# A change to a kernel

A Trainium2 kernel in raw Bass. Each change is traced through the code before it is run; then its result is given, and at the end why.

## The inputs

From the reference program:

~~~python
D_MODEL = 1024
BATCH = 1
SEQ = 512
DEPTH = 2
SSM_GROUP = 16
N_GROUPS = D_MODEL // SSM_GROUP
SSM_STATE = 64
N_HEADS = 16
HEAD_DIM = D_MODEL // N_HEADS
ATTN_DIM = N_HEADS * HEAD_DIM
D_FF = 4 * D_MODEL
Q_BLOCK = 128
N_A_LAYERS = DEPTH // 2
N_B_LAYERS = DEPTH - N_A_LAYERS
RMS_EPS = 1e-6
DT_MIN = 1e-3
DT_MAX = 1e-1
DEPTH_2 = 1
MEM_LEN = 256
DIFF_HEADS = 8
DIFF_HEAD_DIM = 64
DIFF_V_DIM = 2 * DIFF_HEAD_DIM
DIFF_QK_WIDTH = DIFF_HEADS * 2 * DIFF_HEAD_DIM
DIFF_WIDTH = DIFF_HEADS * DIFF_V_DIM
CONV_WIDTH = D_MODEL
CONV_K = 3
MEM_HEADS = 4
MEM_HEAD_DIM = 256
MEM_WIDTH = MEM_HEADS * MEM_HEAD_DIM
N_BRANCH = 3
D_FF_2 = 4 * D_MODEL
NORM_EPS = 1e-6
MASK_VALUE = -1e30
SPLIT_SIZES = (DIFF_QK_WIDTH, DIFF_QK_WIDTH, DIFF_WIDTH, 3 * CONV_WIDTH, MEM_WIDTH, N_BRANCH * D_MODEL)
SPLIT_POINTS = tuple(int(v) for v in np.cumsum(SPLIT_SIZES)[:-1])
PROJ_WIDTH = int(sum(SPLIT_SIZES))
_drawn_inputs = setup_inputs
def setup_inputs(seed=0):
    out = dict(first_inputs(seed))
    for name, value in second_inputs(seed + 1).items():
        if name != "x":
            out[name + "_2"] = value
    return out
def setup_inputs(seed=0):
    import zlib
    import numpy as np
    out = dict(_drawn_inputs(seed))
    spreads = {}
    factors = {'ssm_a_re': 64.0,
     'norm_mem_g_2': 8.0,
     'q_norm_g_2': 6.577,
     'k_norm_g_2': 6.163,
     'lam_k1_2': 2.997,
     'lam_q2_2': 24.141,
     'lam_k2_2': 64.0,
     'subln_g_2': 11.855,
     'mq_norm_g_2': 8.0,
     'mk_norm_g_2': 8.0,
     'norm_mlp_g_2': 3.802}
    for name, (base, spread) in spreads.items():
        noise = np.random.default_rng([zlib.crc32(name.encode()), seed]).standard_normal(out[name].shape)
        drawn = base * np.exp(spread * noise) if base else spread * noise
        out[name] = __import__('jax').numpy.asarray(drawn.astype(out[name].dtype))
    for name, factor in factors.items():
        out[name] = (out[name] * factor).astype(out[name].dtype)
    return out
~~~

## The kernel

This version passes the check below. Parts that the changes do not touch are left out, as marked.

~~~python
import math
from contextlib import ExitStack
import numpy as np
import concourse.bass as bass
from concourse import mybir
F32 = mybir.dt.float32
F32R = mybir.dt.float32r
ACT = mybir.ActivationFunctionType
ALU = mybir.AluOpType
AX = mybir.AxisListType
P = 128
D = 1024
L = 512
KC = D // P
TB = L // P
# ... lines 16 to 32 left out
MH = 4
ML = 256
MB = ML // P
STAGES = [("glu", 16)]
# ... lines 37 to 44 left out
FIRST, COUNT, NSLAB = {}, dict(STAGES), 0
for _n, _c in STAGES:
    FIRST[_n] = NSLAB
    NSLAB += _c
RAW = 4
# ... lines 50 to 54 left out
class Slab:
    def __init__(self, at, idx, it, body):
        self.at, self.idx, self.it, self.body = at, idx, it, body
    def done(self, d=0):
        n = self.at + d + 1
        return n if self.it is None else self.it * self.body + n
    def raw_full(self, d=0):
        n = 16 * ((self.at + d) // RAW + 1)
        return n if self.it is None else self.it * (16 * self.body // RAW) + n
    def chunk(self, per=1):
        n = self.idx // per
        return n if self.it is None else self.it * (self.body // per) + n
class Counts:
    def __init__(self):
        self.n, self.it, self.per = {}, None, {}
    def up(self, sem, by=1):
        self.n[sem] = self.n.get(sem, 0) + by
        return self.now(sem)
    def now(self, sem, d=0):
        n = self.n.get(sem, 0) + d
        return n if self.it is None or not self.per.get(sem) else self.it * self.per[sem] + n
def loop(eng, cnt, times, per):
    before = {s: cnt.n.get(s, 0) for s in per}
    with eng.Fori(0, times) as it:
        cnt.it, cnt.per = it, per
        yield it
        cnt.it, cnt.per = None, {}
# ... lines 82 to 84 left out
def slabs(eng, cnt, name, per, body=4, peel=0):
    first, count = FIRST[name], COUNT[name]
    if first + count == NSLAB:
        peel = count // body
    for s in range(min(peel * body, count)):
        yield Slab(first + s, s, None, 0)
    turns = count // body - peel
    if count % body or turns < 2:
        for s in range(peel * body, count):
            yield Slab(first + s, s, None, 0)
        return
    for it in loop(eng, cnt, turns, per):
        for s in range(body):
            yield Slab(first + peel * body + s, peel * body + s, it, body)
def two_blocks(nc, a):
    ctx = ExitStack()
    base = 16512
    KB = 1024
# ... lines 103 to 110 left out
    XH, XL = at("x_hi", P1 * KB, [KC, L], F32R), at("x_lo", (P1 + 16) * KB, [KC, L], F32R)
    AH, AL = at("a_hi", P2 * KB, [KC, L], F32R), at("a_lo", (P2 + 16) * KB, [KC, L], F32R)
    QH, QL = at("q_hi", P3 * KB, [KC, L], F32R), at("q_lo", (P3 + 16) * KB, [KC, L], F32R)
    KH, KL = at("k_hi", P4 * KB, [KC, L], F32R), at("k_lo", (P4 + 16) * KB, [KC, L], F32R)
    VH2, VL2 = at("v2_hi", P2 * KB, [TB, D], F32R), at("v2_lo", (P2 + 16) * KB, [TB, D], F32R)
    NE = TB * (TB + 1) // 2 * P
# ... lines 117 to 126 left out
    D_E = [at(f"dif_e{i}", (48 + 5 * i) * KB, [NE]) for i in range(2)]
# ... lines 128 to 131 left out
    MXH, MXL = at("mem_xh", (P2 + 8) * KB, [KC, ML], F32R), at("mem_xl", (P2 + 16) * KB, [KC, ML], F32R)
# ... lines 133 to 144 left out
    S = ss("ssm_s", G * NK * 4, [G, NK])
# ... lines 146 to 175 left out
    RB = sm("rms", [L])
    T, T2, SQ, ACC, PSQ = (sm(n, [L]) for n in ("t", "t2", "sq", "acc", "psq"))
    VAL = at("val", (P2 + 28) * KB, [L])
    ident = sm("ident", [P])
    onesd = sm("ones", [P])
    bo64 = sm("ones64", [P])
# ... lines 182 to 190 left out
    MBUF = (T, VAL, at("val2", (P2 + 24) * KB, [L]), at("val3", (P2 + 30) * KB, [L]))
# ... lines 192 to 201 left out
    with ctx:
        LIN = [pb("lin0"), pb("lin1")]
        SCP = ctx.enter_context(nc.psum_tensor("sc", [P, 2 * 512], F32))
# ... lines 205 to 223 left out
        s_used, s_evac = sem("slab_used"), sem("slab_evac")
        s_x, s_hid = sem("x_ready"), sem("hid_ready")
        s_t, s_h = sem("t_ready"), sem("h_ready")
# ... lines 227 to 230 left out
        s_sig, s_sq, s_tp = sem("sig_ready"), sem("square_ready"), sem("transposed")
# ... lines 232 to 235 left out
        s_sc, s_mx, s_e, s_p = sem("scores_done"), sem("max_ready"), sem("exp_ready"), sem("probs_ready")
# ... lines 237 to 258 left out
        def _(sp):
# ... lines 260 to 272 left out
            def z_load(h):
                sp.wait_ge(s_zd[h], 16 * CH)
                sp.dma_start(ZB[:, h * KC // ZP:(h + 1) * KC // ZP, :],
                             a["z"][h * D // ZP:(h + 1) * D // ZP].rearrange("(n p) t -> p n t", p=P)).then_inc(s_zb[h], 16)
# ... lines 277 to 289 left out
            def forget_rows(pair, par):
                h, f = 2 * pair + par, FROW[par]
                sp.wait_ge(s_sc, 3 * (h - 1))
                for r, (dst, src) in enumerate(((FQB, FPH), (FQB, FPL), (FKB, FNH), (FKB, FNL))):
                    sp.dma_start(dst[f + r:f + r + 1, par, :].bitcast(F32), src[h:h + 1, :].bitcast(F32)).then_inc(s_frow[par], 16)
            qkv0 = FIRST["fox_qkv"]
            first, last = (qkv0 + 6) // RAW * RAW, -(-(qkv0 + 30) // RAW) * RAW
# ... lines 297 to 312 left out
        def _(pe):
            c = Counts()
            def linear(sl, xh, xl, cols=L, mid=None, ready=None, mid_at=3):
                b = (sl.at) % 2
                pe.wait_ge(s_lo, sl.done())
                if sl.at >= 2:
                    pe.wait_ge(s_evac, sl.done(-2))
                out = LIN[b][:, 0:cols]
                for k in range(KC):
                    if ready is not None:
                        pe.wait_ge(s_x, ready(k))
                    if k == mid_at and mid is not None:
                        mid()
                    w = slice(k * P, (k + 1) * P)
                    nc.tensor.matmul(out, WH[:, b, w], xh[:, k, 0:cols], start=(k == 0), stop=False)
                    nc.tensor.matmul(out, WH[:, b, w], xl[:, k, 0:cols], start=False, stop=False)
                    last = nc.tensor.matmul(out, WL[:, b, w], xh[:, k, 0:cols], start=False, stop=(k == KC - 1))
                last.then_inc(s_used, 1)
            def mean_square(cols=L, wait=True):
                pe.wait_ge(s_ss, c.up(s_ss))
                nc.tensor.matmul(AUX[:, 0:cols], onesd[:], ACC[:, 0:cols], start=True, stop=True).then_inc(s_ms, 1)
            def chunks(n=KC, per=1):
                x0 = c.now(s_x)
                c.up(s_x, n)
# ... lines 337 to 346 stand in the diff
                pe.wait_ge(s_usq, h + 1)
                for b in range(h * BATCHES // 2, (h + 1) * BATCHES // 2):
                    last = nc.tensor.matmul(AUX[:], bo16, Y[:, b * GB:(b + 1) * GB, :].rearrange("p g k -> p (g k)"),
# ... lines 350 to 405 left out
            stage("glu", QH, QL, ready=chunks())
            def mlp(name):
                ready = chunks()
                hid0 = c.now(s_hid)
                buf = [(AH, AL), (QH, QL)]
                for part in ("up0", "up1", "down0", "up2", "down1", "up3", "down2", "down3"):
                    q = int(part[-1])
                    if part[:-1] == "up":
                        stage(f"{name}.{part}", XH, XL, L, ready, True)
                        ready = None
                    else:
                        pe.wait_ge(s_hid, hid0 + KC * (q + 1))
# ... lines 418 to 424 stand in the diff
                        last = nc.tensor.transpose(TR[0][:, b * P:(b + 1) * P], t[:, b * P:(b + 1) * P], ident[:])
                    last.then_inc(s_tp, 1)
                before = None
                for sl in slabs(pe, c, name, {s_x: 4}, peel=1):
# ... lines 429 to 440 stand in the diff
                for qb in (q for bank in BANKS for q in bank):
                    n = (qb + 1) * P
                    out = CS[qb]
# ... lines 444 to 449 left out
            def causal_transposes(E):
# ... lines 451 to 458 left out
                last.then_inc(s_tp, 1)
            def causal_values(out, vh, vl, ph, pl, cols):
                for kb in range(TB):
# ... lines 462 to 464 left out
                    dst = out[:, kb * P:L]
# ... lines 466 to 475 left out
            def values_turn():
                for b in range(TB):
                    last = nc.tensor.transpose(TR[1][:, b * P:(b + 1) * P], T2[:, b * P:(b + 1) * P], ident[:])
                last.then_inc(s_tp, 1)
            qkv = [Slab(FIRST["fox_qkv"] + i, i, None, 0) for i in range(COUNT["fox_qkv"])]
            def probs_out(pair, par):
# ... lines 482 to 493 left out
                for kb in range(TB):
                    product(kb, True)
                product(TB - 1, False).then_inc(s_o, 1)
            X0 = c.now(s_x)
            early = [Slab(FIRST["fox_o"] + i, i, None, 0) for i in range(2)]
            def fox_o_part(sl, chunks_of):
# ... lines 500 to 503 left out
                for k in chunks_of:
                    pe.wait_ge(s_x, X0 + 2 * (k + 1))
                    w = slice(k * P, (k + 1) * P)
                    nc.tensor.matmul(LIN[b][:], WH[:, b, w], QH[:, k, :], start=(k == 0), stop=False)
                    nc.tensor.matmul(LIN[b][:], WH[:, b, w], QL[:, k, :], start=False, stop=False)
# ... lines 509 to 515 stand in the diff
            pe.wait_ge(s_evac, qkv[2].done())
            values_turn()
            for pair in range(HEADS // 2):
                more = pair + 1 < HEADS // 2
                nxt = qkv[3 * pair + 3:3 * pair + 6]
                if more:
                    linear(nxt[0], XH, XL)
                else:
                    fox_o_part(early[0], range(KC - 1))
                pe.wait_ge(s_e, c.up(s_e, TB))
# ... lines 526 to 529 left out
                if more:
                    linear(nxt[1], AH, AL, mid=lambda: probs_out(pair, 0), mid_at=5)
# ... lines 532 to 537 left out
                if more:
                    linear(nxt[2], AH, AL)
                probs_out(pair, 1)
                pe.wait_ge(s_e, c.up(s_e, TB))
# ... lines 542 to 545 left out
            c.up(s_x, HEADS)
            for sl in early:
                fox_o_part(sl, range(KC - 1, KC))
            for i in range(2, COUNT["fox_o"]):
                linear(Slab(FIRST["fox_o"] + i, i, None, 0), QH, QL)
            mlp("mlp2")
            def final_mean_squares():
# ... lines 553 to 575 stand in the diff
                    for i, qb in enumerate(bank):
                        n, q = (qb + 1) * P, slice(qb * P, (qb + 1) * P)
                        nc.tensor.matmul(CS[qb], QH[rows, h, q], KH[rows, h, 0:n], start=(i == 0), stop=False)
                        nc.tensor.matmul(CS[qb], QH[rows, h, q], KL[rows, h, 0:n], start=False, stop=False)
                        nc.tensor.matmul(CS[qb], QL[rows, h, q], KH[rows, h, 0:n], start=False, stop=False)
                for bank in BANKS:
# ... lines 582 to 593 stand in the diff
                    dif_scores(h + 1, 0)
                linear(Slab(FIRST["conv"] + 3 * h + 2, 3 * h + 2, None, 0), XH, XL)
                pe.wait_ge(s_pl, c.up(s_pl, 3))
                causal_values(TR[0], VH2, VL2, D_PH, D_PL, slice(h * P, (h + 1) * P))
                if h + 1 < DH:
                    pe.wait_ge(s_e, c.up(s_e, TB))
                    dif_scores(h + 1, 1)
                pe.wait_ge(s_sq, c.up(s_sq))
                nc.tensor.matmul(AUX[:], onesd[:], SQ[:], start=True, stop=True).then_inc(s_ms, 1)
            c.up(s_x, 2 * DH)
            def mixed(name, xh, xl):
                for sl in slabs(pe, c, name, {}, peel=1):
                    if sl.idx % 2 == 0:
                        linear(sl, XH, XL)
                    else:
                        if sl.idx == 1:
                            pe.wait_ge(s_x, c.now(s_x))
                        linear(sl, xh, xl)
            mixed("dif_o", QH, QL)
# ... lines 613 to 623 stand in the diff
                    for j in range(2):
                        ch = 2 * h + j
                        nc.tensor.matmul(MS[qb], QH[:, ch, q], MKH[:, ch, :], start=(j == 0), stop=False)
                        nc.tensor.matmul(MS[qb], QH[:, ch, q], MKL[:, ch, :], start=False, stop=False)
# ... lines 628 to 640 stand in the diff
                    for kb in range(MB):
                        last = nc.tensor.transpose(TR[kb][:, qb * P:(qb + 1) * P], M_E[:, qb, kb * P:(kb + 1) * P], ident[:])
# ... lines 643 to 648 stand in the diff
                    cols = slice((2 * h + j) * P, (2 * h + j + 1) * P)
                    for kb in range(MB):
                        nc.tensor.matmul(MO[j][:], MVH[:, kb, cols], M_PH[:, kb, :], start=(kb == 0), stop=False)
                        nc.tensor.matmul(MO[j][:], MVH[:, kb, cols], M_PL[:, kb, :], start=False, stop=False)
                        last = nc.tensor.matmul(MO[j][:], MVL[:, kb, cols], M_PH[:, kb, :], start=False, stop=(kb == MB - 1))
                    last.then_inc(s_o, 1)
            stage("mem_o", QH, QL, ready=chunks())
            stage("merge_o", KH, KL, ready=chunks())
            mlp("mlp3")
        @block.scalar
        def _(act):
# ... lines 660 to 669 left out
            def hi(dst, src, scale=1.0):
                nc.scalar.activation(dst, src, ACT.Copy, scale=scale).then_inc(s_h, 1)
            def root(y, ms, per=D, ready=s_ms):
                act.wait_ge(ready, c.up(ready))
# ... lines 674 to 676 left out
            def root_and_half_square(y, ms, t, per):
                root(y, ms, per)
                act.wait_ge(s_rt, c.now(s_rt))
                nc.scalar.activation(t, y, ACT.Square, scale=0.5 ** 0.5).then_inc(s_rt, 1)
                c.up(s_rt)
            act.dma_start(T2[:, 0:5 * G], a["ssm_s"]).then_inc(s_in[0], 16)
            for dst, name in ((Bre, "b_re"), (Bim, "b_im"), (GR, "gain_r")):
                act.dma_start(dst[:], a[name]).then_inc(s_in[5], 16)
            for dst, name in ((Cre, "c_re"), (Cim, "c_im")):
                act.dma_start(dst[:], a[name]).then_inc(s_in[4], 16)
# ... lines 687 to 708 left out
            act.wait_ge(s_rt, c.now(s_rt))
# ... lines 710 to 776 left out
            def mlp(name, next_gain, squares=False):
                root(RB[:], AUX[:])
                buf = (AH, QH)
                for part in ("up0", "up1", "down0", "up2", "down1", "up3", "down2", "down3"):
                    q = int(part[-1])
                    up = part[:-1] == "up"
                    for sl in slabs(act, c, f"{name}.{part}", {s_t: 4} if up else {}):
                        split_hi(sl)
                        if up:
                            act.wait_ge(s_t, c.up(s_t))
                            hi(row(buf[q % 2], sl.chunk()), T2[:])
                        elif q == QUARTERS - 1 and next_gain:
                            act.wait_ge(s_evac, sl.done())
                            n = sl.chunk()
                            for g, dst in next_gain:
                                hi(row(dst, n), row(R, n), gain(g, n))
                            if squares:
# ... lines 794 to 802 stand in the diff
            split_hi(Slab(FIRST["fox_f"], 0, None, 0))
            act.dma_start(lamv[:], a["lamv"]).then_inc(s_in[3], 16)
            hd = slice(0, HEADS)
            def fox_slab(j):
                return Slab(FIRST["fox_qkv"] + j, j, None, 0)
            def fox_q_hi(j):
                act.wait_ge(s_evac, fox_slab(j).done())
                for par in range(2):
                    hi(FQB[HALF[par], par, :], T[HALF[par], :])
                    nc.scalar.activation(FQA[HALF[par], par, :], T[HALF[par], :], ACT.Copy).then_inc(s_dup, 1)
            def fox_k_hi(j):
                act.wait_ge(s_evac, fox_slab(j).done())
                for par in range(2):
                    hi(FKA[HALF[par], par, :], T[HALF[par], :])
                    nc.scalar.activation(FKA[HALF[1 - par], par, :], T[HALF[par], :], ACT.Copy).then_inc(s_dup, 1)
# ... lines 818 to 826 left out
            def forget_rows(par):
                f = FROW[par]
                for r, (dst, src) in enumerate(((FQB, FPH), (FQB, FPL), (FKB, FNH), (FKB, FNL))):
                    act.dma_start(dst[f + r:f + r + 1, par, :].bitcast(F32), src[par:par + 1, :].bitcast(F32)).then_inc(s_frow[par], 16)
            for par in range(2):
                forget_rows(par)
            def causal_exps(E, comp=0):
                for bank in BANKS:
                    act.wait_ge(s_mx, c.up(s_mx))
                    for qb in bank:
                        nc.scalar.activation(E[:, E_OFF[qb]:E_OFF[qb] + (qb + 1) * P], CS[qb], ACT.Exp, bias=mx[:, comp, qb:qb + 1],
                                             accum_out=sums[:, comp, qb:qb + 1]).then_inc(s_e, 1)
            def causal_hi(dst):
                act.wait_ge(s_tp, c.up(s_tp))
                for bank, n in ((0, L), (1, L), (2, 2 * P)):
                    nc.scalar.activation(dst[:, bank * L:bank * L + n], TR[bank][:, 0:n], ACT.Copy).then_inc(s_ph, 1)
# ... lines 843 to 846 left out
            def fox_out(par, ch):
                act.wait_ge(s_sum, 2 * ch + par + 1)
                nc.scalar.activation(QH[HALF[par], ch, :], ACC[HALF[par], :], ACT.Copy).then_inc(s_oh, 1)
            def fox_v_hi(par):
                act.wait_ge(s_tp, c.up(s_tp))
# ... lines 852 to 858 left out
            for pair in range(HEADS // 2):
# ... lines 860 to 876 left out
                if more:
                    causal_exps(F_E[0])
                    fox_v_hi((pair + 1) % 2)
            def residual_hi(name, g):
                for sl in slabs(act, c, name, {}):
                    split_hi(sl)
                    act.wait_ge(s_evac, sl.done())
                    hi(row(XH, sl.chunk()), row(R, sl.chunk()), gain(g, sl.chunk()))
# ... lines 885 to 887 left out
            residual_hi("fox_o", "mlp1")
            act.wait_ge(s_gfm, 1)
            mlp("mlp2", (("final_mix", XH),), True)
# ... lines 891 to 903 stand in the diff
                        his(i - group)
                    if sl.at != FIRST["dif_q"]:
                        split_hi(sl)
                    if i % group == group - 1:
                        root_and_half_square(ACC[:, 0:cols], AUX[:, 0:cols], T2[:, 0:cols], per)
                    else:
# ... lines 910 to 924 stand in the diff
                split_hi(conv[1])
                causal_hi(D_PH)
                if h + 1 < DH:
                    causal_exps(D_E[0], 0)
                split_hi(conv[2])
                act.wait_ge(s_t, c.up(s_t))
                hi(KH[:, h, :], CY[:, h, :])
                act.wait_ge(s_o, c.up(s_o))
                nc.scalar.activation(T[:], TR[0][:], ACT.Copy).then_inc(s_oh, 1)
                nc.scalar.activation(SQ[:], TR[0][:], ACT.Square).then_inc(s_sq, 1)
                root_and_half_square(ACC[:], AUX[:], T2[:], 2 * HD)
            dif_out(DH - 1)
            def mixed(name, b):
                for sl in slabs(act, c, name, {s_mg: 2}):
                    split_hi(sl)
                    if sl.idx % 2 == 0:
                        act.wait_ge(s_evac, sl.done())
                        nc.scalar.activation(SQ[:], T[:], ACT.Sigmoid, bias=gain(b, sl.chunk(2))).then_inc(s_sig, 1)
                    else:
                        c.up(s_mg)
            act.wait_ge(s_evac, FIRST["conv"] + COUNT["conv"])
            act.wait_ge(s_o, c.now(s_o))
# ... lines 947 to 949 left out
            for n in range(KC):
                hi(MXH[:, n, :], MX[:, n, :], vec["memg"][:, n:n + 1])
            root(MRB[:], AUX[:, 0:ML])
# ... lines 953 to 966 stand in the diff
                for kb in range(MB):
                    nc.scalar.activation(M_PH[:, kb, :], TR[kb][:], ACT.Copy).then_inc(s_ph, 1)
                if h + 1 < MH:
                    mem_exps()
                split_hi(Slab(FIRST["mem_g"] + 2 * h + 1, 2 * h + 1, None, 0))
                for j in range(2):
                    act.wait_ge(s_o, c.up(s_o))
                    nc.scalar.activation(QH[:, 2 * h + j, :], MO[j][:], ACT.Copy).then_inc(s_oh, 1)
            act.wait_ge(s_evac, FIRST["mem_g"] + COUNT["mem_g"])
            for n in range(KC):
                nc.scalar.activation(MG[n][:], MG[n][:], ACT.Sigmoid, bias=gain("bg2", n)).then_inc(s_sig, 1)
            for n in range(KC):
                split_hi(Slab(FIRST["mem_o"] + n, n, None, 0))
                act.wait_ge(s_mg, c.up(s_mg))
                hi(KH[:, n, :], M[:, n, :])
# ... lines 982 to 984 left out
        def _(dve):
# ... lines 986 to 997 left out
            def lo(dst, src, h, ready, scale=1.0):
                dve.wait_ge(s_h, c.up(s_h))
                STT(out=dst, in0=src, scalar=scale, in1=f32(h), op0=ALU.mult, op1=ALU.subtract).then_inc(ready, 1)
# ... lines 1001 to 1006 left out
            def split_read():
                dve.wait_ge(s_x, c.now(s_x))
# ... lines 1009 to 1145 left out
            for sl in slabs(dve, c, "glu", {s_sig: 2, s_t: 2, s_h: 2, s_x: 2}, peel=1):
# ... lines 1147 to 1151 left out
                else:
# ... lines 1153 to 1155 left out
                    TT(T[:], VAL[:], SQ[:], ALU.mult).then_inc(s_evac, 1)
                    dve.wait_ge(s_evac, sl.done())
                    TT(row(R, n), row(R, n), T[:], ALU.add).then_inc(s_t, 1)
# ... lines 1159 to 1161 left out
            def mlp(name, next_gain):
                inv_rms(RB[:], AUX[:])
                hid = ((AH, AL), (QH, QL))
                for part in ("up0", "up1", "down0", "up2", "down1", "up3", "down2", "down3"):
# ... lines 1166 to 1168 left out
                    for sl in slabs(dve, c, f"{name}.{part}", {s_t: 4, s_h: 4, s_hid: 4} if up else {s_h: 4 * len(next_gain), s_x: 4 * len(next_gain)} if last else {}):
                        dve.wait_ge(s_used, sl.done())
                        n = sl.chunk()
                        if up:
                            TT(T[:], LIN[sl.at % 2][:], RB[:], ALU.mult).then_inc(s_evac, 1)
                            dve.wait_ge(s_evac, sl.done())
                            STT(out=T2[:], in0=T[:], scalar=0.0, in1=T[:], op0=ALU.max, op1=ALU.mult).then_inc(s_t, 1)
# ... lines 1176 to 1178 left out
                            lo(row(l, n), T2[:], row(h, n), s_hid)
                        else:
# ... lines 1181 to 1183 left out
                            if last and next_gain:
                                dve.wait_ge(s_evac, sl.done())
                                for g, h, l in next_gain:
# ... lines 1187 to 1197 stand in the diff
            def fox_evac(j, scale):
                sl = Slab(FIRST["fox_qkv"] + j, j, None, 0)
                dve.wait_ge(s_used, sl.done())
                dve.wait_ge(s_qk, c.now(s_qk))
                dve.wait_ge(s_dup, c.now(s_dup))
                STT(out=T[:], in0=LIN[sl.at % 2][:], scalar=scale, in1=RB[:], op0=ALU.mult, op1=ALU.mult).then_inc(s_evac, 1)
            def fox_q_lo():
                for par in range(2):
                    lo(FQA[HALF[1 - par], par, :], T[HALF[par], :], FQB[HALF[par], par, :], s_qk)
                c.up(s_dup, 2)
            def fox_k_lo():
                for par in range(2):
                    lo(FKB[HALF[par], par, :], T[HALF[par], :], FKA[HALF[par], par, :], s_qk)
                c.up(s_dup, 2)
            def fox_weights(j):
                split_lo(Slab(FIRST["fox_qkv"] + j, j, None, 0))
            def fox_value(j):
                sl = Slab(FIRST["fox_qkv"] + j, j, None, 0)
                dve.wait_ge(s_used, sl.done())
                dve.wait_ge(s_vt, c.now(s_vt))
                TT(T2[:], LIN[sl.at % 2][:], RB[:], ALU.mult).then_inc(s_evac, 1)
# ... lines 1219 to 1222 left out
            TT(FZ[hd, :], LIN[f_slab.at % 2][hd, :], RB[hd, :], ALU.mult).then_inc(s_evac, 1)
# ... lines 1224 to 1245 left out
            def causal_max(comp=0):
                for bank in BANKS:
                    dve.wait_ge(s_sc, c.up(s_sc))
                    for qb in bank:
                        i = nc.vector.tensor_reduce(mx[:, comp, qb:qb + 1], CS[qb], axis=AX.X, op=ALU.max, negate=True)
                    i.then_inc(s_mx, 1)
# ... lines 1252 to 1256 left out
            def fox_probs(E):
                dve.wait_ge(s_e, c.up(s_e, TB))
# ... lines 1259 to 1263 left out
            def fox_sum(par):
                dve.wait_ge(s_fold, c.up(s_fold))
                dve.wait_ge(s_x, c.now(s_x))
                TT(ACC[HALF[par], :], TR[0][0:HD, :], FOLD[par][0:HD, :], ALU.add).then_inc(s_sum, 1)
            def fox_out(par, ch):
                dve.wait_ge(s_oh, c.up(s_oh))
                TT(QL[HALF[par], ch, :], ACC[HALF[par], :], f32(QH[HALF[par], ch, :]), ALU.subtract).then_inc(s_x, 1)
# ... lines 1271 to 1320 left out
            TS(col["kg"], col["kg"], -1.0, None, ALU.mult)
            TS(col["sub"], col["sub"], -(1.0 - LAM_INIT) * (2 * HD / D) ** 0.5, None, ALU.mult)
            for n in ("mq0", "mq1", "mk0", "mk1"):
                scale = -(2 * P / D) ** 0.5 * ((2 * P) ** -0.5 if n[1] == "q" else 1.0)
# ... lines 1325 to 1331 left out
            mlp("mlp2", (("final_mix", XH, XL),))
            split_lo(Slab(FIRST["dif_q"], 0, None, 0))
            dve.wait_ge(s_xsum, 1)
            STT(out=SQ[:], in0=ACC[:], scalar=EPS, in1=PSQ[:], op0=ALU.mult, op1=ALU.add).then_inc(s_xcomb, 1)
            inv_root(RB[:], AUX[:], T2[:], EPS * EPS)
# ... lines 1337 to 1348 stand in the diff
                    if i and i % group == 0:
                        los(i - group)
                    if sl.at != FIRST["dif_q"]:
# ... lines 1352 to 1357 stand in the diff
                        s = bufs[(i - group + 1 + j) % len(bufs)][:, 0:cols]
                        STT(out=s, in0=s, scalar=col[gs[j]], in1=ACC[:, 0:cols], op0=ALU.mult, op1=ALU.mult).then_inc(s_t, 1)
# ... lines 1360 to 1369 stand in the diff
                after(TS(rs[:, 1, :], rs[:, 1, :], nlam[:], None, ALU.mult))
                for qb in (q for bank in BANKS for q in bank):
                    s = slice(E_OFF[qb], E_OFF[qb] + (qb + 1) * P)
                    after(TS(D_E[0][:, s], D_E[0][:, s], rs[:, 0, qb:qb + 1], None, ALU.mult))
                    STT(out=D_E[0][:, s], in0=D_E[1][:, s], scalar=rs[:, 1, qb:qb + 1], in1=D_E[0][:, s],
                        op0=ALU.mult, op1=ALU.add).then_inc(s_p, 1)
            def dif_norm():
                minus_inv_rms(ACC[:], AUX[:], L, 2 * HD)
                dve.wait_ge(s_oh, c.up(s_oh))
                STT(out=T[:], in0=T[:], scalar=col["sub"], in1=ACC[:], op0=ALU.mult, op1=ALU.mult).then_inc(s_t, 1)
# ... lines 1380 to 1390 stand in the diff
                dve.wait_ge(s_used, conv[0].done())
                TT(u, LIN[conv[0].at % 2][:], RB[:], ALU.mult).then_inc(s_evac, 1)
                split_lo(conv[0])
                if h:
                    dif_lo(h - 1)
                dve.wait_ge(s_used, conv[1].done())
                dve.wait_ge(s_evac, conv[0].done())
                TT(u, LIN[conv[1].at % 2][:], u, ALU.mult).then_inc(s_evac, 1)
                split_lo(conv[1])
                dve.wait_ge(s_evac, conv[1].done())
                after(TT(u, u, RB[:], ALU.mult))
                causal_lo(D_PH, D_PL)
                if h + 1 < DH:
                    causal_max(0)
# ... lines 1405 to 1407 left out
                dve.wait_ge(s_used, conv[2].done())
                TT(y, LIN[conv[2].at % 2][:], y, ALU.mult).then_inc(s_evac, 1)
                split_lo(conv[2])
                dve.wait_ge(s_evac, conv[2].done())
                TT(y, y, RB[:], ALU.mult).then_inc(s_t, 1)
# ... lines 1413 to 1416 left out
            def mixed(name, first=False):
                per = {s_sig: 2, s_mg: 2}
                for sl in slabs(dve, c, name, per):
                    dve.wait_ge(s_used, sl.done())
                    if sl.idx % 2 == 0:
                        split_read()
                        TT(T[:], LIN[sl.at % 2][:], RB[:], ALU.mult).then_inc(s_evac, 1)
# ... lines 1424 to 1427 left out
                    if first:
# ... lines 1429 to 1433 left out
                    TT(T2[:], LIN[sl.at % 2][:], SQ[:], ALU.mult).then_inc(s_evac, 1)
                    split_lo(sl)
                    dve.wait_ge(s_evac, sl.done())
                    TT(row(M, n), row(M, n), T2[:], ALU.add).then_inc(s_mg, 1)
                    c.up(s_mg)
            mixed("dif_o", first=True)
            for n in range(KC):
                lo(MXL[:, n, :], MX[:, n, :], MXH[:, n, :], s_x, gain("memg", n))
            inv_rms(MRB[:], AUX[:, 0:ML], ML)
# ... lines 1443 to 1449 stand in the diff
                        dve.wait_ge(s_sc, c.up(s_sc))
                    i = nc.vector.tensor_reduce(mx[:, 0, qb:qb + 1], MS[qb], axis=AX.X, op=ALU.max, negate=True)
                    if qb % 2:
                        i.then_inc(s_mx, 1)
            def mem_gate(i):
                sl = Slab(FIRST["mem_g"] + i, i, None, 0)
# ... lines 1456 to 1467 stand in the diff
                for kb in range(MB):
                    dve.wait_ge(s_ph, c.up(s_ph))
                    i = TT(M_PL[:, kb, :], TR[kb][:], f32(M_PH[:, kb, :]), ALU.subtract)
                i.then_inc(s_pl, 1)
                mem_gate(2 * h + 1)
                for j in range(2):
                    dve.wait_ge(s_oh, c.up(s_oh))
                    TT(QL[:, 2 * h + j, :], MO[j][:], f32(QH[:, 2 * h + j, :]), ALU.subtract).then_inc(s_x, 1)
                    c.up(s_x)
            for n in range(KC):
                sl = Slab(FIRST["mem_o"] + n, n, None, 0)
                dve.wait_ge(s_used, sl.done())
                dve.wait_ge(s_sig, c.up(s_sig))
                if n:
                    dve.wait_ge(s_mg, c.now(s_mg))
                TT(T2[:], LIN[sl.at % 2][:], MG[n][:], ALU.mult).then_inc(s_evac, 1)
                split_lo(sl)
                dve.wait_ge(s_evac, sl.done())
                TT(M[:, n, :], M[:, n, :], T2[:], ALU.add).then_inc(s_mg, 1)
# ... lines 1487 to 1493 left out
        def _(pool):
# ... lines 1495 to 1552 left out
            def residual_squares(stage):
                for n in range(KC):
                    pool.wait_ge(s_evac, FIRST[stage] + n + 1)
# ... lines 1556 to 1584 left out
        return np.stack(parts, axis=1).reshape(-1, P, D)
    def mlp(w1, w2):
        up, down = cols(w1), [cols(w2[q * D:(q + 1) * D]) for q in range(QUARTERS)]
# ... lines 1588 to 1646 left out
~~~

## The check

Each version is built for the chip and then run in the instruction-level simulator with its race detector on. The run must end, and the outputs must be finite and agree with the reference within bounds. A version can fail by a data race, a semaphore race, a deadlock, NaN or inf, wrong values, a read of memory that it has not written, or a refusal by the build. The simulator fills memory that was never written with NaN and refuses most reads of bytes that still belong to an earlier tile. The race detector takes semaphore waits and drains, with what follows from them, as order. Queue order serves between TensorE's matmuls and transposes, except in the row-tile case below; on another engine it does not order a compute instruction's write after an earlier compute instruction's read, whatever the distance. It also counts as data races, when nothing orders them, two engines on one PSUM bank and 32-partition quadrant, reads included; two matmuls from different row tiles of one tiling mode into one bank and quadrant; and two Pool instructions in which different Q7 cores both read or both write the same 16 partitions, the cores being counted from each operand's start partition. A wait on an engine's compute instruction covers its earlier compute instructions. Most reads of SBUF or PSUM bytes last written under another tensor's name are refused, padding included.

## Change 1, to the kernel above

~~~diff
--- before.py
+++ after.py
@@ -337,10 +337,13 @@
                 return lambda k: x0 + per * (k + 1)
             def stage(name, xh, xl, cols=L, ready=None, norm=False):
                 first = ready is not None
+                second = None
                 for sl in slabs(pe, c, name, {}, peel=int(first)):
-                    linear(sl, xh, xl, cols, ready=ready if first else None)
-                    if first and norm:
-                        mean_square()
+                    if second is not None:
+                        linear(sl, xh, xl, cols, second, None, 2)
+                    else:
+                        linear(sl, xh, xl, cols, ready=ready if first else None)
+                    second = mean_square if first and norm else None
                     first = False
             pe.wait_ge(s_const, 1)
             for h in range(2):
@@ -418,7 +421,7 @@
                         stage(f"{name}.{part}", *buf[q % 2])
                 c.up(s_hid, KC * QUARTERS)
             mlp("mlp1")
-            def to_keys(name, xh, xl, cols=L, blocks=TB):
+            def to_keys(name, xh, xl, cols=L, blocks=TB, first=None, behind=None):
                 def turn(t, x_seen):
                     pe.wait_ge(s_x, x_seen)
                     for b in range(blocks):
@@ -429,12 +432,16 @@
                     def mid():
                         pe.wait_ge(s_evac, sl.done(-1))
                         turn((T, T2)[(sl.idx + 1) % 2], c.now(s_x, -1))
-                    linear(sl, xh, xl, cols, mid if before else None)
+                    linear(sl, xh, xl, cols, mid if before else first)
+                    if behind is not None and before is None:
+                        behind()
                     before = sl
                     c.up(s_x)
-                pe.wait_ge(s_evac, FIRST[name] + COUNT[name])
-                turn(T2, c.now(s_x, -1))
-            stage("fox_f", AH, AL, L, chunks(2 * KC, 2), True)
+                def last_turn():
+                    pe.wait_ge(s_evac, FIRST[name] + COUNT[name])
+                    turn(T2, c.now(s_x, -1))
+                return last_turn
+            stage("fox_f", AH, AL, L, chunks(2 * KC, 2))
             def prob_place(kb):
                 return [(0, 0, 0), (1, 0, L), (2, 0, 2 * L), (1, 3 * P, L + 3 * P)][kb]
             def causal_scores(par):
@@ -509,7 +516,7 @@
                     last = nc.tensor.matmul(LIN[b][:], WL[:, b, w], QH[:, k, :], start=False, stop=(k == KC - 1))
                 if chunks_of[-1] == KC - 1:
                     last.then_inc(s_used, 1)
-            linear(qkv[0], XH, XL)
+            linear(qkv[0], XH, XL, mid=mean_square, mid_at=1)
             linear(qkv[1], AH, AL)
             linear(qkv[2], AH, AL)
             fox_scores(0)
@@ -553,23 +560,20 @@
                 pe.wait_ge(s_xcomb, 1)
                 nc.tensor.matmul(AUX[:], onesd[:], SQ[:], start=True, stop=True).then_inc(s_ms, 1)
                 nc.tensor.matmul(TR[1][:], onesd[:], ACC[:], start=True, stop=True).then_inc(s_ms, 1)
-            def head_norm(name, ones, xh, xl, cols=L, group=1, ready=None):
+            def head_norm(name, ones, xh, xl, cols=L, group=1, ready=None, first=None, before_last=None):
                 def means(i):
                     pe.wait_ge(s_sq, c.up(s_sq))
                     nc.tensor.matmul(AUX[:, 0:cols], ones[:], SQ[:, 0:cols],
                                      start=i % group == 0, stop=i % group == group - 1).then_inc(s_ms, 1)
                 for i in range(COUNT[name]):
                     late = i == 1 and ready is not None
-                    mid = None if i == 0 else final_mean_squares if late else (lambda: means(i - 1))
+                    mid = first if i == 0 else final_mean_squares if late else (lambda: means(i - 1))
+                    if before_last is not None and i == COUNT[name] - 1:
+                        before_last()
                     linear(Slab(FIRST[name] + i, i, None, 0), xh, xl, cols, mid, None if i else ready)
                     if late:
                         means(0)
-                means(COUNT[name] - 1)
-            head_norm("dif_q", bo64, XH, XL, ready=chunks())
-            head_norm("dif_k", bo64, XH, XL)
-            c.up(s_x, 2 * KC)
-            to_keys("dif_v", XH, XL)
-            pe.wait_ge(s_x, c.now(s_x))
+                return lambda: means(COUNT[name] - 1)
             def dif_scores(h, comp):
                 rows = slice(HD * comp, HD * comp + HD)
                 for bank in BANKS:
@@ -582,12 +586,22 @@
                     for qb in bank:
                         last = nc.tensor.matmul(CS[qb][:, qb * P:(qb + 1) * P], identr[:], maskr[:], start=False, stop=(qb == bank[-1]))
                     last.then_inc(s_sc, 1)
-            dif_scores(0, 0)
-            pe.wait_ge(s_e, c.up(s_e, TB))
-            dif_scores(0, 1)
+            dif_x0 = c.now(s_x)
+            def first_scores():
+                pe.wait_ge(s_x, dif_x0 + 2 * KC + 1)
+                dif_scores(0, 0)
+            def second_scores():
+                pe.wait_ge(s_e, c.up(s_e, TB))
+                dif_scores(0, 1)
+            tail = head_norm("dif_q", bo64, XH, XL, ready=chunks())
+            tail = head_norm("dif_k", bo64, XH, XL, first=tail, before_last=first_scores)
+            c.up(s_x, 2 * KC)
+            tail = to_keys("dif_v", XH, XL, first=tail, behind=second_scores)
             for h in range(DH):
                 for i in range(2):
-                    linear(Slab(FIRST["conv"] + 3 * h + i, 3 * h + i, None, 0), XH, XL)
+                    linear(Slab(FIRST["conv"] + 3 * h + i, 3 * h + i, None, 0), XH, XL, mid=tail if h + i == 0 else None)
+                if h == 0:
+                    pe.wait_ge(s_x, c.now(s_x))
                 causal_transposes(D_E[0])
                 pe.wait_ge(s_e, c.up(s_e, TB))
                 if h + 1 < DH:
@@ -613,11 +627,6 @@
             c.up(s_x, KC)
             mean_square(ML)
             mixed("conv_o", KH, KL)
-            head_norm("mem_k", onesd, MXH, MXL, ML, 2)
-            c.up(s_x, KC)
-            to_keys("mem_v", MXH, MXL, ML, MB)
-            head_norm("mem_q", onesd, XH, XL, L, 2)
-            pe.wait_ge(s_x, c.up(s_x, KC))
             def mem_scores(h):
                 for qb in range(TB):
                     q = slice(qb * P, (qb + 1) * P)
@@ -628,13 +637,21 @@
                         last = nc.tensor.matmul(MS[qb], QL[:, ch, q], MKH[:, ch, :], start=False, stop=(j == 1))
                     if qb % 2:
                         last.then_inc(s_sc, 1)
-            def mem_gate(i):
-                linear(Slab(FIRST["mem_g"] + i, i, None, 0), XH, XL)
-            mem_scores(0)
+            def mem_gate(i, mid=None):
+                linear(Slab(FIRST["mem_g"] + i, i, None, 0), XH, XL, mid=mid)
+            tail = head_norm("mem_k", onesd, MXH, MXL, ML, 2)
+            c.up(s_x, KC)
+            tail = to_keys("mem_v", MXH, MXL, ML, MB, first=tail)
+            mem_x0 = c.now(s_x)
+            def first_mem_scores():
+                pe.wait_ge(s_x, mem_x0 + 2)
+                mem_scores(0)
+            tail = head_norm("mem_q", onesd, XH, XL, L, 2, first=tail, before_last=first_mem_scores)
             for h in range(MH):
-                mem_gate(2 * h)
+                mem_gate(2 * h, tail if h == 0 else None)
                 pe.wait_ge(s_e, c.up(s_e, TB))
                 if h + 1 < MH:
+                    pe.wait_ge(s_x, mem_x0 + 2 * (h + 2))
                     mem_scores(h + 1)
                 for qb in range(TB):
                     pe.wait_ge(s_p, c.up(s_p))
@@ -643,6 +660,8 @@
                 last.then_inc(s_tp, 1)
                 mem_gate(2 * h + 1)
                 pe.wait_ge(s_pl, c.up(s_pl))
+                if h == 0:
+                    pe.wait_ge(s_x, c.up(s_x, KC))
                 if h >= 1:
                     pe.wait_ge(s_x, c.now(s_x, 2 * h))
                 for j in range(2):
@@ -794,9 +813,11 @@
                                 nc.scalar.activation(row(XQ, n), row(R, n), ACT.Square).then_inc(s_xq, 1)
                                 nc.scalar.activation(row(XQG, n), row(R, n), ACT.Square, scale=gain("final", n)).then_inc(s_xq, 1)
             mlp("mlp1", (("mix1", XH), ("kv", AH)))
-            def keys(name, dst, blocks=TB):
+            def keys(name, dst, blocks=TB, behind=None):
                 for sl in slabs(act, c, name, {s_tp: 4}):
                     split_hi(sl)
+                    if behind is not None and sl.idx == 0:
+                        behind()
                     act.wait_ge(s_tp, c.up(s_tp))
                     hi(dst[:, 0:blocks, bass.ds(sl.chunk() * P, P)], TR[0][:, 0:blocks * P].rearrange("p (b d) -> p b d", b=blocks))
             root(RB[:], AUX[:])
@@ -891,13 +912,15 @@
             split_hi(Slab(FIRST["dif_q"], 0, None, 0))
             root(RB[:], AUX[:], None)
             root(PSQ[:], TR[1][:])
-            def head_norm(name, dst, bufs, cols=L, group=1, per=D):
+            def head_norm(name, dst, bufs, cols=L, group=1, per=D, before_last=None):
                 def his(first):
                     for i in range(first, first + group):
                         act.wait_ge(s_t, c.up(s_t))
                         hi(dst[:, i, :], bufs[i % len(bufs)][:, 0:cols])
                 for i in range(COUNT[name]):
                     sl = Slab(FIRST[name] + i, i, None, 0)
+                    if before_last is not None and i == COUNT[name] - 1:
+                        before_last()
                     act.wait_ge(s_evac, sl.done())
                     nc.scalar.activation(SQ[:, 0:cols], bufs[i % len(bufs)][:, 0:cols], ACT.Square).then_inc(s_sq, 1)
                     if i and i % group == 0:
@@ -910,15 +933,15 @@
                         act.wait_ge(s_ms, c.up(s_ms))
                 his(COUNT[name] - group)
             head_norm("dif_q", QH, (T, VAL))
-            head_norm("dif_k", KH, (T, VAL))
-            keys("dif_v", VH2)
+            head_norm("dif_k", KH, (T, VAL), before_last=lambda: causal_exps(D_E[0], 0))
+            keys("dif_v", VH2, behind=lambda: causal_exps(D_E[1], 1))
             def dif_out(n):
                 act.wait_ge(s_t, c.up(s_t))
                 hi(QH[:, n, :], T[:])
-            causal_exps(D_E[0], 0)
             for h in range(DH):
                 conv = [Slab(FIRST["conv"] + 3 * h + i, 3 * h + i, None, 0) for i in range(3)]
-                causal_exps(D_E[1], 1)
+                if h:
+                    causal_exps(D_E[1], 1)
                 if h:
                     dif_out(h - 1)
                 split_hi(conv[0])
@@ -953,14 +976,13 @@
             mixed("conv_o", "bg1")
             head_norm("mem_k", MKH, MBUF, ML, 2, 2 * P)
             keys("mem_v", MVH, MB)
-            head_norm("mem_q", QH, MBUF, L, 2, 2 * P)
             def mem_exps():
                 for qb in range(TB):
                     if qb % 2 == 0:
                         act.wait_ge(s_mx, c.up(s_mx))
                     nc.scalar.activation(M_E[:, qb, :], MS[qb], ACT.Exp,
                                          bias=mx[:, 0, qb:qb + 1], accum_out=sums[:, 0, qb:qb + 1]).then_inc(s_e, 1)
-            mem_exps()
+            head_norm("mem_q", QH, MBUF, L, 2, 2 * P, mem_exps)
             for h in range(MH):
                 split_hi(Slab(FIRST["mem_g"] + 2 * h, 2 * h, None, 0))
                 act.wait_ge(s_tp, c.up(s_tp))
@@ -1187,11 +1209,13 @@
                                     lo(row(l, n), row(R, n), row(h, n), s_x, gain(g, n))
                 dve.wait_ge(s_evac, FIRST[name + ".down3"] + KC)
             mlp("mlp1", (("mix1", XH, XL), ("kv", AH, AL)))
-            def keys(name, rb, h, l, cols=L, blocks=TB):
+            def keys(name, rb, h, l, cols=L, blocks=TB, behind=None):
                 for sl in slabs(dve, c, name, {s_h: 4, s_x: 4}):
                     dve.wait_ge(s_used, sl.done())
                     TT((T, T2)[sl.idx % 2][:, 0:cols], LIN[sl.at % 2][:, 0:cols], rb, ALU.mult).then_inc(s_evac, 1)
                     split_lo(sl)
+                    if behind is not None and sl.idx == 0:
+                        behind()
                     s = bass.ds(sl.chunk() * P, P)
                     lo(l[:, 0:blocks, s], TR[0][:, 0:cols].rearrange("p (b d) -> p b d", b=blocks), h[:, 0:blocks, s], s_x)
             inv_rms(RB[:], AUX[:])
@@ -1337,12 +1361,14 @@
             resid_root = c.up(s_rt)
             def norm_resid(n):
                 STT(out=R[:, n, :], in0=R[:, n, :], scalar=gain("final", n), in1=PSQ[:], op0=ALU.mult, op1=ALU.mult).then_inc(s_rnorm, 1)
-            def head_norm(name, rb, gs, h, l, bufs, cols=L, group=1, per=D):
+            def head_norm(name, rb, gs, h, l, bufs, cols=L, group=1, per=D, before_last=None, in_last=None):
                 def los(first):
                     for i in range(first, first + group):
                         lo(l[:, i, :], bufs[i % len(bufs)][:, 0:cols], h[:, i, :], s_x)
                 for i in range(COUNT[name]):
                     sl = Slab(FIRST[name] + i, i, None, 0)
+                    if before_last is not None and i == COUNT[name] - 1:
+                        before_last()
                     dve.wait_ge(s_used, sl.done())
                     split_read()
                     TT(bufs[i % len(bufs)][:, 0:cols], LIN[sl.at % 2][:, 0:cols], rb, ALU.mult).then_inc(s_evac, 1)
@@ -1352,6 +1378,8 @@
                         split_lo(sl)
                     if i % group < group - 1:
                         continue
+                    if in_last is not None and i == COUNT[name] - 1:
+                        in_last()
                     minus_inv_rms(ACC[:, 0:cols], AUX[:, 0:cols], cols, per)
                     dve.wait_ge(s_evac, sl.done())
                     for j in range(group):
@@ -1360,10 +1388,10 @@
                         c.up(s_t)
                 los(COUNT[name] - group)
             head_norm("dif_q", RB[:], ["qg"], QH, QL, (T, VAL))
-            head_norm("dif_k", RB[:], ["kg"], KH, KL, (T, VAL))
+            head_norm("dif_k", RB[:], ["kg"], KH, KL, (T, VAL), before_last=causal_max)
             dve.wait_ge(s_rt, resid_root)
             refine(PSQ[:], TR[1][:], T2[:], EPS)
-            keys("dif_v", RB[:], VH2, VL2)
+            keys("dif_v", RB[:], VH2, VL2, behind=lambda: causal_max(1))
             def dif_probs():
                 dve.wait_ge(s_e, c.up(s_e, 2 * TB))
                 after(nc.vector.reciprocal(rs[:], sums[:]))
@@ -1380,11 +1408,10 @@
                 c.up(s_t)
             def dif_lo(n):
                 lo(QL[:, n, :], T[:], QH[:, n, :], s_x)
-            causal_max(0)
             for h in range(DH):
                 conv = [Slab(FIRST["conv"] + 3 * h + i, 3 * h + i, None, 0) for i in range(3)]
-                causal_max(1)
                 if h:
+                    causal_max(1)
                     dif_norm()
                 dif_probs()
                 u, y = CU[:, h, :], CY[:, h, :]
@@ -1443,7 +1470,6 @@
             mixed("conv_o")
             head_norm("mem_k", MRB[:], ["mk0", "mk1"], MKH, MKL, MBUF, ML, 2, 2 * P)
             keys("mem_v", MRB[:], MVH, MVL, ML, MB)
-            head_norm("mem_q", RB[:], ["mq0", "mq1"], QH, QL, MBUF, L, 2, 2 * P)
             def mem_max():
                 for qb in range(TB):
                     if qb % 2 == 0:
@@ -1456,12 +1482,15 @@
                 dve.wait_ge(s_used, sl.done())
                 TT(MG[i][:], LIN[sl.at % 2][:], RB[:], ALU.mult).then_inc(s_evac, 1)
                 split_lo(sl)
-            mem_max()
-            for h in range(MH):
+            def mem_probs():
                 dve.wait_ge(s_e, c.up(s_e, TB))
                 after(nc.vector.reciprocal(rs[:, 0, :], sums[:, 0, :]))
                 for qb in range(TB):
                     TS(M_E[:, qb, :], M_E[:, qb, :], rs[:, 0, qb:qb + 1], None, ALU.mult).then_inc(s_p, 1)
+            head_norm("mem_q", RB[:], ["mq0", "mq1"], QH, QL, MBUF, L, 2, 2 * P, mem_max, mem_probs)
+            for h in range(MH):
+                if h:
+                    mem_probs()
                 mem_gate(2 * h)
                 if h + 1 < MH:
                     mem_max()
~~~

### Trace

1. Hunks in the diff's order.
   - PE `stage`: `mean_square` moves into the second slab at k=2 (AUX, s_ss, s_ms).
   - PE `to_keys`: gains `first` and `behind`, and returns `last_turn` (TR[0], s_tp, s_evac, s_x).
   - `fox_f` loses its norm; `mean_square` becomes `mid` of `qkv[0]` at k=1.
   - PE `head_norm`: gains `first` and `before_last`, and returns the last `means` (AUX, s_sq, s_ms).
   - PE differential head 0: scores for component 0 go before the last `dif_k` slab, component 1 after the first `dif_v` slab (CS, s_sc, s_e).
   - PE memory part: `first_mem_scores` goes before the last `mem_q` slab; later heads wait on s_x.
   - ACT: `keys` gains `behind`; `head_norm` gains `before_last`; exps move (D_E, sums, s_mx, s_e).
   - DVE: the same for `causal_max` and `mem_max`/`mem_probs` (mx, rs, M_E, s_sc, s_mx, s_p).

2. `stage`: does the positional call bind correctly? `linear(sl, xh, xl, cols, second, None, 2)` fills `mid`, `ready`, `mid_at`, so the hook fires at k=2 of slab 1. `second` is then reset to None because `first` is False. It fires once, since `peel=1` emits slabs 0 to 3 outside any loop. Slab 1 needs `s_lo` for its weights, and the split calls appear to run ahead of the slab being evacuated (split_lo follows the evacuation of the same buffer parity); the helper is left out. Nothing printed makes slab 1's weights depend on the mean. Closed.

3. `fox_f`: it is one slab, so its mean lands in `qkv[0]` at k=1. `linear(qkv[0])` waits `s_evac` for done(-2), the slab before `fox_f`, whose evacuation does not use the new RB. The `fox_f` evacuation, which uses RB, is not awaited until `qkv[1]`. No cycle shows.

4. `last_turn` evaluates `c.now(s_x, -1)` late. Does the count move first? For `dif_v` it runs in the first conv slab, and the printed `c.up(s_x, 2 * DH)` comes after the conv loop. For `mem_v` it runs in the first `mem_q` slab; `c.up(s_x, KC)` is now at h==0 further on. The value is the old one. Closed.

5. `dif_x0 + 2 * KC + 1`: 8 increments from `dif_q`, and `ready=chunks()` has already raised the PE count by 8 before the call, although `dif_x0` is read before that `chunks()`. So the total is 8 for the residual chunks, 8 for `dif_q`, plus 1 for chunk 0 of `dif_k`. DVE gives that chunk at i=1 by `los(0)`, before i=7. The wait is correct. For memory, `mem_x0 + 2` is `mem_q` chunks 0 and 1, given at i=2. Correct.

6. PE `behind`: `slabs(pe, c, name, {s_x: 4}, peel=1)` for `dif_v`. VH2 has D=1024 columns filled in slices of P, so eight slabs. `turns = 8 // 4 - 1 = 1`, less than 2, so all eight are unrolled. `behind()` runs after slab 0 only: one `dif_scores(0, 1)`, with one s_sc per bank.

7. ACT `keys`: is slab 0 met once there too? The line is `for sl in slabs(act, c, name, {s_tp: 4})`, without `peel`. `dif_v` is not the last stage, so `peel` stays 0 and `turns = 8 // 4 - 0 = 2`. The test `turns < 2` fails, and the generator enters `loop(eng, cnt, turns, per)`, a `Fori(0, 2)`. It yields `Slab(first + s, s, it, 4)` for s = 0 to 3. The Python condition `sl.idx == 0` is true for s=0 while the body is built, so `behind()` is emitted inside the body. At run time it executes in trip 0 (slab 0) and again in trip 1 (slab 4).

8. DVE `keys` has the same form: `slabs(dve, c, name, {s_h: 4, s_x: 4})`, no peel, two turns, `causal_max(1)` emitted at s=0. It too runs for slab 0 and slab 4. PE therefore produces the scores once, while max and exp each run twice.

9. Which values do the waits have in trip 1? `Counts.now` adds `it * per` only for semaphores in `per`. s_mx on ACT and s_sc on DVE are not in it, so both waits are constants. Let M be s_mx before component 1, with two banks taken for illustration. DVE trip 0 raises it to M+2; ACT trip 0 waits M+1, M+2. In trip 1, DVE's s_sc wait is already met, so it rereads CS, rewrites `mx[:, 1, qb]` and raises s_mx to M+4. ACT in trip 1 waits M+1 and M+2 again, both long met.

10. Does something else order the two second passes? ACT trip 1 executes `split_hi(sl)`, then the exps reading `CS[qb]` and `bias=mx[:, comp, qb:qb + 1]`. DVE trip 1 executes the evacuation, `split_lo(sl)`, then the reduces. A handshake with `split_hi` could place that split before the reduces, but the exps come after it on ACT. The next ACT wait on s_tp and the next DVE wait on s_h both come after these accesses. DVE's trip 1 follows the s_h of slab 3, which covers only the trip 0 exps. So DVE's write of `mx` and ACT's read of it in trip 1 have no semaphore between them.

11. The banks agree: both engines read the same CS banks and quadrants in trip 1. The Trainium skill's PSUM page says ScalarE reads against VectorE reads on one bank and quadrant also collide and are not arbitrated. The simulator counts that as a race as well.

12. Later effects: ACT adds four extra s_e, so `dif_probs` can pass `c.up(s_e, 2 * TB)` early. The surplus s_mx lets `causal_exps(D_E[0], 0)` for head 1 pass before its max. These follow after trip 1 of `dif_v`. Surplus counts make waits pass, so no hang arises there.

13. Memory hooks: `head_norm` uses `for i in range(COUNT[name])`, fully unrolled, so `before_last` and `in_last` run once. `mem_probs` then runs once per head. Nothing fails there.

14. Forecast: the certain fault is the hook inside the two-trip loops of ACT and DVE for `dif_v`. It is met first as unordered accesses to `mx` and the CS banks in trip 1, ahead of the surplus semaphore counts. A data race is expected.

Verdict before the run: it fails with a data race (chance of passing: 4 in 100).

### Result

The version failed with a data race.

~~~text
PsumBankConflict: PSUM bank conflict (core 0): DVE READ(sc) and the earlier Activation READ(sc) both use PSUM bank 3, partitions 0-31, and nothing orders them: the earlier instruction is Activation instruction #737 and engine DVE is only synchronized with Activation instructions through #736.
Prior Instruction I-12110 : ACT Activation wait:S[max_ready]>=52 out=[dt.float32@dif_e1_79_set+768:[[1280, 128], [1, 512]], dt.float32@sums_142_set+7:[[8, 128], [1, 1]]] in=[dt.float32@sc_set+512:[[1024, 128], [1, 512]], dt.float32@mx_141_set+7:[[8, 128], [1, 1]], 1, 0] func=ActivationFunctionType.Exp  update:S[exp_ready]++1
Current Instruction I-16728 : DVE TensorReduce wait:S[scores_done]>=52 out=[dt.float32@mx_141_set+7:[[8, 128], [1, 1]]] in=[dt.float32@sc_set+512:[[1024, 128], [1, 512]]] op=AluOpType.max axis=AxisListType.X negate=True  update:S[max_ready]++1
~~~

## Trying a fix

Steps 7 to 11 found this: `behind()` sits in the two-trip `dif_v` loops. Activation #737 still waits `max_ready` 52 while DVE repeats its reduce on `scores_done` 52, both reading bank 3. Peeling both `keys` generators, as PE does, emits each hook once; `mem_v` has none.

~~~diff
--- before.py
+++ after.py
@@ -815,5 +815,5 @@
             mlp("mlp1", (("mix1", XH), ("kv", AH)))
             def keys(name, dst, blocks=TB, behind=None):
-                for sl in slabs(act, c, name, {s_tp: 4}):
+                for sl in slabs(act, c, name, {s_tp: 4}, peel=int(behind is not None)):
                     split_hi(sl)
                     if behind is not None and sl.idx == 0:
@@ -1211,5 +1211,5 @@
             mlp("mlp1", (("mix1", XH, XL), ("kv", AH, AL)))
             def keys(name, rb, h, l, cols=L, blocks=TB, behind=None):
-                for sl in slabs(dve, c, name, {s_h: 4, s_x: 4}):
+                for sl in slabs(dve, c, name, {s_h: 4, s_x: 4}, peel=int(behind is not None)):
                     dve.wait_ge(s_used, sl.done())
                     TT((T, T2)[sl.idx % 2][:, 0:cols], LIN[sl.at % 2][:, 0:cols], rb, ALU.mult).then_inc(s_evac, 1)
~~~

With `peel=1` one turn remains, so all eight `dif_v` slabs unroll on both engines. The hook runs once, `scores_done`, `max_ready` and `exp_ready` match again, and the other counts advance per slab to the same totals. `bass.ds` now takes a plain integer here. The larger risk is a later fault hidden so far, likely in the moved memory scores, where the place of `M_E` is left out. The printed order there holds, so a pass is likely. Chance of passing: 86 in 100.

The patched version passed the check.

The run confirms that peeling both `keys` generators removes the fault, and that the moved memory scores, which the forecast feared, pass too; it was not run on a chip. The patch cures the fault, adds no wait and keeps every hook of the change. It gives up only the two-trip hardware loops of `dif_v` on ACT and DVE, now unrolled. Neither peel was run alone.

## Why change 1 failed

A Python test on the slab index inside `Fori` is decided once, while the body is built, so what it emits runs in every trip; that rule comes from `slabs` and `loop`. Before the change the score reductions and exps stood outside `keys`, once per head and component. By the Trainium skill's PSUM page a chip can be harmed too, since nothing keeps the repeated reads apart: overlapping ScalarE and VectorE reads of one bank and quadrant mostly return wrong data.

The trace in hindsight. Step 7 decided it, by running the generator with `peel` 0 and getting two turns; steps 9 to 11 carried it to the collision on the score banks. The two waits for 52 in the message bear out step 9's constants, and `mx_141_set+7` is component 1, query block 3. It names the PSUM bank rather than the `mx` write, though the same two instructions also touch that element. Step 2's split order and step 10's `split_hi` handshake rest on left-out helpers. Steps 6 and 7 infer the slab count of eight, and step 9 took two banks for illustration. The printed wait `sp.wait_ge(s_sc, 3 * (h - 1))` points to three per head and component instead: 48 for the 16 earlier heads and 3 for component 0 make 52 the first bank of component 1. Step 9's M+2 and M+4 would then be M+3 and M+6, with the same conclusion. Step 12's surplus s_e and s_mx are absent from the patched version, where each hook runs once.

To carry over. When a change adds a once-only hook under a Python test on the slab index, work out for every engine whether the slab generator unrolls or builds a hardware loop, and whether the hook's semaphores are in that loop's per-trip counts.
